# A change to a kernel

A Trainium2 kernel in Tile. Each change is traced through the code before it is run; then its result is given, and at the end why.

## The inputs

From the reference program:

~~~python
D_MODEL = 1024
BATCH = 1
SEQ = 2048
DEPTH = 1
N_MIXERS = 4
EPS = 1e-6
CONV_WIDTH = 31
HGRN_EXPAND = 128
HGRN_HEADS = D_MODEL // HGRN_EXPAND
HGRN_CHUNK = 64
POOL_WINDOWS = (2, 4, 8, 16)
POOL_GROUPS = len(POOL_WINDOWS)
POOL_DIM = D_MODEL // POOL_GROUPS
SB_HEADS = 16
SB_HEAD_DIM = D_MODEL // SB_HEADS
SB_BLOCK = 128
MOE_GROUPS = 4
MOE_EXPERTS_PER_GROUP = 8
MOE_EXPERTS = MOE_GROUPS * MOE_EXPERTS_PER_GROUP
MOE_TOP_K = 2
MOE_HIDDEN = D_MODEL // 2
MOE_BLOCK = 128
kernel_name = "hybrid_interleaved_conv_hgrn2_pool_stickbreak_hmoe"
_drawn_inputs = setup_inputs
def setup_inputs(seed: int = 0) -> dict:
    key = jax.random.key(seed)
    ks = iter(jax.random.split(key, 40))
    def nrm(shape, scale):
        return jax.random.normal(next(ks), shape, jnp.float32) * scale
    D = D_MODEL
    NA, NB, NC, ND = (_n_layers_of(m) for m in range(N_MIXERS))
    inv = D ** -0.5
    E, F = MOE_EXPERTS, MOE_HIDDEN
    return {
        "x": nrm((BATCH, SEQ, D), 1.0),
        "c": nrm((BATCH, D), 1.0),
        "ada_w": nrm((DEPTH, D, 6 * D), 0.5 * inv),
        "ada_b": nrm((DEPTH, 6 * D), 0.02),
        "norm_mix_g": 1.0 + nrm((DEPTH, D), 0.05),
        "norm_ffn_g": 1.0 + nrm((DEPTH, D), 0.05),
        "final_g": 1.0 + nrm((D,), 0.05),
        "conv_w_in": nrm((NA, D, 2 * D), inv),
        "conv_b_in": nrm((NA, 2 * D), 0.02),
        "conv_w_dw": nrm((NA, CONV_WIDTH, D), CONV_WIDTH ** -0.5),
        "conv_b_dw": nrm((NA, D), 0.02),
        "conv_ln_g": 1.0 + nrm((NA, D), 0.05),
        "conv_ln_b": nrm((NA, D), 0.02),
        "conv_w_out": nrm((NA, D, D), inv),
        "hgrn_w_in": nrm((NB, D, 4 * D), inv),
        "hgrn_lb_logits": nrm((DEPTH, D), 0.5),
        "hgrn_norm_g": 1.0 + nrm((NB, D), 0.05),
        "hgrn_w_out": nrm((NB, D, D), inv),
        "pool_w": nrm((NC, POOL_GROUPS, POOL_DIM, POOL_DIM), POOL_DIM ** -0.5),
        "pool_b": nrm((NC, D), 0.02),
        "pool_scale": 1.0 + nrm((NC, D), 0.1),
        "sb_w_qkv": nrm((ND, D, 3 * D), inv),
        "sb_w_out": nrm((ND, D, D), inv),
        "moe_w_rg": nrm((DEPTH, D, MOE_GROUPS), inv),
        "moe_b_rg": nrm((DEPTH, MOE_GROUPS), 0.01),
        "moe_w_re": nrm((DEPTH, D, E), inv),
        "moe_b_re": nrm((DEPTH, E), 0.01),
        "moe_w_gate": nrm((DEPTH, E, D, F), inv),
        "moe_w_up": nrm((DEPTH, E, D, F), inv),
        "moe_w_down": nrm((DEPTH, E, F, D), F ** -0.5),
    }
def setup_inputs(seed=0):
    import zlib
    import numpy as np
    out = dict(_drawn_inputs(seed))
    spreads = {}
    factors = {'ada_b': 2.886,
     'norm_mix_g': 4.592,
     'norm_ffn_g': 3.051,
     'conv_b_in': 8.0,
     'conv_b_dw': 7.935,
     'conv_ln_g': 4.365,
     'conv_ln_b': 8.0,
     'moe_b_rg': 8.0,
     'moe_b_re': 8.0}
    for name, (base, spread) in spreads.items():
        noise = np.random.default_rng([zlib.crc32(name.encode()), seed]).standard_normal(out[name].shape)
        drawn = base * np.exp(spread * noise) if base else spread * noise
        out[name] = __import__('jax').numpy.asarray(drawn.astype(out[name].dtype))
    for name, factor in factors.items():
        out[name] = (out[name] * factor).astype(out[name].dtype)
    return out
~~~

## The kernel

This version passes the check below. Parts that the changes do not touch are left out, as marked.

~~~python
import math
from contextlib import ExitStack
import concourse.bass as bass
import concourse.tile as tile
from concourse import mybir
from concourse._compat import with_exitstack
from concourse.bass import ds
F32 = mybir.dt.float32
F16 = mybir.dt.float16
F32R = mybir.dt.float32r
BF16 = mybir.dt.bfloat16
I32 = mybir.dt.int32
U32 = mybir.dt.uint32
AF = mybir.ActivationFunctionType
OP = mybir.AluOpType
AX = mybir.AxisListType
PSUM = bass.MemoryType.PSUM
DRAM = bass.MemoryType.DRAM
P = 128
T = 2048
D = 1024
KD = D // P
F = 512
KF = F // P
E = 32
OUT_ROWS = T + P
G = 4
EG = 8
NT = T // P
CH = 512
N = [512, 512, 512, 512]
NCH = len(N)
NS = NCH * KD
PIECES = [(c, 0, n) for c, n in enumerate(N)]
PIECES[-1:] = [(len(N) - 1, h * N[-1] // 2, N[-1] // 2) for h in range(2)]
T0 = [sum(N[:c]) for c in range(NCH)]
TPC = [n // P for n in N]
W = 31
HALO = W - 1
EPS = 1e-6
PROFILE = ([(3, 32), (3, 0), (2, 64), (2, 32), (2, 0), (1, 64), (1, 64)] + [(1, 32)] * 6 + [(1, 0)] * 9
           + [(0, 64)] * 8 + [(0, 32)] * 2)
EARLY = 2
EREST = PROFILE[0][1]
NEARLY = EARLY * 128 + EREST
NRB = T // P
NOV = T * 2 // P + E
LATE = 1
assert PROFILE[LATE][1] == 0
ORDER = [
# ... lines 51 to 56 left out
RAWB, HLB, TB, RPB = 6, 12, 12, 2
FIRSTL = 1
LASTU = 600
LATER = {0: 1, 1: 1, 2: 1}
TABS, XSA, WPRI, ALT = 9, 1, 1000, 2
FIRST = (6,)
MODS = [0, 0, 1, 0, 1, 1, 1, 1, 1, 1, 1, 0, 1, 1, 1, 1, 1, 1, 1, 1]
X1P, X1E, JT = 2000, 'prod', 'x1'
XRV = [0, 2, 4, 0]
PACE = [[0, 0, 1, 1, 1, 1, 2, 2], [0, 0, 1, 1, 1, 1, 2, 2], [1, 1, 1, 1, 2, 2, 0, 0]]
ROUTE = [0, 0, 1500, 1500, 1500]
FINISH = [1500, 0, 1500, 1500, 750]
SQV = 2
MOE_URGENT = 600
TAPS = [[(0, 18), (1, 16), (2, 13), (2, 13), (2, 13), (2, 13), (2, 13), (2, 13)],
# ... lines 72 to 74 left out
MAXQ = max(q for t in TAPS for q, _ in t)
RW = CH + 4 * (MAXQ - 1)
WPB, WRB, UPB = 8, 1, 4
TMPB = {"acc2": 2, "prod": 3, "x1": 2}
BANKS = {"po": 1, "pa": 1, "pg": 1, "tr": 2, "lg": 1, "acc": 1, "out": 1}
LAG_DW, LAG_LN, LAG_OUT = 1, 2, 3
DELAY = 1
AFT = (3, 4)
FIRST_AFTER = 2
URGENT = 1500
COLS = {}
# ... lines 86 to 90 left out
NCOLS = _n
class Ring:
    def __init__(s, pool, name, n, *a):
        s.pools, s.next = [pool(f"{name}{i}", 1, *a) for i in range(n)], 0
    def tile(s, shape, dt, name):
        s.next += 1
        return s.pools[(s.next - 1) % len(s.pools)].tile(shape, dt, tag="t", name=name)
@with_exitstack
def moe_kernel(ctx, tc, x, xT, cols, ada, fing, w_in, w_out, b_r, wgu, wd, out):
    nc = tc.nc
    V, S, Q = nc.vector, nc.scalar, nc.gpsimd
    const = ctx.enter_context(tc.tile_pool(name="const", bufs=1, reuse_waits="tile"))
    dram = ctx.enter_context(tc.tile_pool(name="dram", bufs=1, space=DRAM))
    x2acc = dram.tile([T + P, D], F32, name="x2acc")
    x1n_d = dram.tile([T, D], F32, name="x1n_d")
    wi_d = dram.tile([2, KD, 2, P, 4 * 256], F32, name="wi_d")
    wo_d = dram.tile([2, KD, P, D], F32, name="wo_d")
    g2_d = dram.tile([1, D], F32, name="g2_d")
    u_d = dram.tile([KD, P, HALO + T], F32, name="u_d")
    tab_d = dram.tile([E * P * NRB, 3], I32, name="tab_d")
    ov_d = dram.tile([NOV, 3], I32, name="ov_d")
    tabv = tab_d[:].rearrange("(e o b) c -> e o b c", o=P, b=NRB)
    p1 = ExitStack()
    def ct(shape, dt=F32, name=None):
        return const.tile(shape, dt, name=name)
    colt = ct([P, NCOLS], name="colt")
    with tc.high_priority(offset=3 * URGENT):
        nc.sync.dma_start(colt[:], cols)
    def col(name):
        a, b = COLS[name]
        return colt[:, a:b]
# ... lines 122 to 161 left out
    def pool(name, bufs=1, stack=None, **kw):
        return (stack or p1).enter_context(tc.tile_pool(name=name, bufs=bufs, reuse_waits="tile", **kw))
# ... lines 164 to 183 left out
    wr2 = c1.tile([P, KD, 64], F32, name="wr2")
    two = c1.tile([P, 36], F32, name="two")
    V.tensor_tensor(two[:], ident[:, :36], ident[:, 64:100], op=OP.add)
    halo = c0.tile([P, KD, HALO], F32, name="halo")
    V.memset(halo[:], 0.0)
    ent = c2.tile([P, NT, 2, 3], I32, name="ent")
    Q.iota(ent[:].rearrange("p i q c -> p i (q c)"), pattern=[[P, NT], [0, 6]], base=0, channel_multiplier=1)
    ini = c0.tile([P, NRB, 3], I32, name="ini")
    V.memset(ini[:].bitcast(F32), 0.0)
    Q.iota(ini[:, :, 1], pattern=[[0, NRB]], base=T, channel_multiplier=1)
    ebase = c2.tile([P, E], F32, name="ebase")
    V.tensor_scalar(ebase[:], iota_row[:, :E], float(P * NRB), None, op0=OP.mult)
    euler = c2.tile([P, 4 * (G + 1)], F32, name="euler")
    V.memset(euler[:], math.e)
    def urgent(offset=URGENT):
        return tc.high_priority(offset=offset)
    def group(name, slot):
        return grp[slot].tile([P, 4, D], F32, tag="grp", name=name)
    def bank(tag, name):
        return ps[tag].tile([P, 512], F32, tag=tag, name=name)
    def tmp(tag, name, shape=(P, 512), dt=F32):
        return sp[tag].tile(list(shape), dt, tag=tag, name=name)
    def raw(name, early):
        pool, tag = (zp, "zz") if early else (wr, name)
        return pool.tile([P, D], F32, tag=tag, name=name)
    def rsqrt(dst, src, n, scale, tag="ms"):
        m = sm.tile([P, 4], F32, tag=tag, name="ms")
        V.tensor_scalar(m[:, :n], src, scale, EPS, op0=OP.mult, op1=OP.add)
        Q.tensor_tensor(dst, m[:, :n], mhalf[:, :n], op=OP.pow)
    ca = c1.tile([P, KD, 32], F32, name="ca")
    sel = c1.tile([P, 1], F32, name="sel")
    with urgent(2 * URGENT):
        V.memset(ca[:], 0.0)
        S.activation(ca[:, :, 0], col("c"), AF.Silu)
        pi = c1.tile([P, 1], I32, name="pi32")
# ... lines 219 to 221 left out
    def mod_rows(n):
        if n < KD // 2:
            return [raw("adar", True)[:] for _ in range(2)]
        if n < KD - 2:
            if n == KD // 2:
                adag.append(group("adag", 1))
            return [adag[0][:, 2 * (n - KD // 2) + i, :] for i in range(2)]
        return [wp.tile([P, D], F32, tag="w", name="adar")[:] for _ in range(2)]
    adag = []
    def mod_pair(bs, early=None):
        with urgent():
            rs = [wp.tile([P, D], F32, tag="w", name="adar")[:] for _ in bs] if early is None else mod_rows(early)
# ... lines 234 to 241 left out
            mr = sm.tile([P, 2, P], F32, tag="modr", name="modr", bufs=1) if early is None else tmp("prod", "modr", (P, 2, P))
            S.activation(mr[:], pb[:, :2 * P].rearrange("p (i q) -> p i q", q=P), AF.Copy)
            for i, b in enumerate(bs):
                nc.tensor.matmul(pb[:, 2 * P + i:2 * P + i + 1], mr[:, i, :], sel[:], start=True, stop=True)
            if bs[1] == bs[0] + 1:
                V.tensor_tensor(modc[:, bs[0]:bs[0] + 2], pb[:, 2 * P:2 * P + 2], col("adab")[:, bs[0]:bs[0] + 2], op=OP.add)
# ... lines 248 to 251 left out
    def prep_load(c):
        xs = group("xs", c == 1)
        t0 = T0[c] // P
        if c == 1:
            with tc.issue_after(u_stores[XSA].ins):
                nc.sync.dma_start(xs[:, :TPC[c], :], x[T0[c]:T0[c] + N[c], :].rearrange("(i p) d -> p i d", p=P))
        elif c == 0:
            for i in range(TPC[c]):
                nc.sync.dma_start(xs[:, i, :], x[(t0 + i) * P:(t0 + i + 1) * P, :])
        else:
            nc.sync.dma_start(xs[:, :TPC[c], :], x[T0[c]:T0[c] + N[c], :].rearrange("(i p) d -> p i d", p=P))
        return xs
    def prep_norm(c, xs):
        with urgent():
            ss = sm.tile([P, 4], F32, tag="ss", name="ss")
            rs = sm.tile([P, 4], F32, tag="rs", name="rs")
# ... lines 268 to 271 left out
            for i in range(TPC[c]):
                if c == 0 and i % 2:
                    V.tensor_scalar(xs[:, i, :], xs[:, i, :], rs[:, i:i + 1], None, op0=OP.mult)
                else:
                    S.activation(xs[:, i, :], xs[:, i, :], AF.Copy, scale=rs[:, i:i + 1])
    def parts(a):
        return a.rearrange("p (i q) -> p i q", q=P)
    def split(v, h, l):
        S.activation(h, v, AF.Copy)
        V.tensor_tensor(l, v, h.bitcast(F32), op=OP.subtract)
    def prep_tr(c, xs, k):
        with urgent():
            n = N[c]
            pb = bank("tr", "xT")
            for i in range(TPC[c]):
                nc.tensor.transpose(pb[:, i * P:(i + 1) * P], xs[:, i, k * P:(k + 1) * P], ident[:])
            h = hp[f"hh{k}"].tile([P, CH], F32R, name="hh", tag="h")
            l = hp[f"hl{k}"].tile([P, CH], F32R, name="hl", tag="h")
            v = pb[:, :n]
            S.activation(v, v, AF.Identity, bias=modc[:, k:k + 1], scale=A1[:, k:k + 1])
            split(v, h[:, :n], l[:, :n])
            hT[k] = (h, l)
    def w_unit(c, src, dst, priority=WPRI, kept=0):
        with urgent(priority):
            h = wp.tile([P, D], F32R, tag="w", name="wh")
            l = wp.tile([P, D], F32R, tag="w", name="wl")
# ... lines 298 to 309 left out
    def gemm(po, w, xx, n):
        for k in range(KD):
            xh, xl = xx[k]
            wh, wl = (w[m][:, k * P:(k + 1) * P] if len(w) == 2 else w[2 * m + k // 4][:, k % 4 * P:(k % 4 + 1) * P]
                      for m in range(2))
            nc.tensor.matmul(po[:, :n], wh, xh[:, :n], start=(k == 0), stop=False)
            nc.tensor.matmul(po[:, :n], wh, xl[:, :n], start=False, stop=False)
            nc.tensor.matmul(po[:, :n], wl, xh[:, :n], start=False, stop=(k == KD - 1))
    def w_last(j):
        if j < KD // 2:
            return w_unit(NCH - 1, None, (wo_d[0, j], wo_d[1, j]), 1)
        w = []
        for m, tag in enumerate(("hh", "hl")):
            for h in range(2):
                t = hp[f"{tag}{2 * j + h - KD}"].tile([P, CH], F32R, name="wlast", tag="h")
                nc.sync.dma_start(t[:].bitcast(F32), wo_d[m, j][:, h * 512:(h + 1) * 512])
                w.append(t)
        return w
    u_stores = {}
    made = {}
    def w_units(c, j):
        return [w_unit(c, w_in[j, q], (wi_d[0, j, q], wi_d[1, j, q]), kept=LATER.get(j, 0)) for q in (1, 0)]
    def conv_in(c, j):
        n = N[c]
        u = up.tile([P, HALO + CH], F32, tag="u", name="u")
        uv = u[:, HALO:HALO + n]
        wg, wa = made.pop((c, j), None) or w_units(c, j)
        bg, ba = ("po", "lg") if c == 0 and j % 2 and j < ALT else ("pg", "pa")
        pg = bank(bg, "pg")
        gemm(pg, wg, hT, n)
        with urgent():
            S.activation(u[:, :HALO], halo[:, j, :], AF.Copy)
            S.activation(uv, pg[:, :n], AF.Tanh, bias=bh[:, 8 + j:9 + j], scale=0.5)
        pa = bank(ba, "pa")
        gemm(pa, wa, hT, n)
# ... lines 345 to 351 left out
    d32 = sm.tile([P, 32], F32, tag="d32", name="d32", bufs=1)
# ... lines 353 to 356 left out
    nc.scalar.dma_start(u_d[:, :, :HALO].rearrange("j p w -> p j w"), halo[:])
    rows = {}
    def pe_taps(c, j, acc):
        n = N[c]
        nq = TAPS[c][j][0]
        rw = n + 4 * (nq - 1)
        if c * KD + j == NS - 1:
            last = group("R", 0)[:].rearrange("p i d -> p (i d)")
            R = last[:, 4 * (D - RW):].rearrange("p (g w) -> p g w", g=4)
            Wd = last[:, 4 * (D - RW) - 128 * MAXQ:4 * (D - RW)].rearrange("p (q c) -> p q c", c=32)
        else:
            R = rp.tile([P, 4, RW], F32, tag="R", name="R")
            Wd = wdp.tile(shw, F32, tag="Wd", name="Wd")
        wj = col("w_pe")[:, j * 4 * MAXQ:(j + 1) * 4 * MAXQ]
        with urgent():
            Q.tensor_tensor(Wd[:, :, :], d32[:, None, :].to_broadcast(shw), wj[:, :, None].to_broadcast(shw), op=OP.mult)
            for s in range(4):
                rows[c * KD + j] = nc.sync.dma_start(R[32 * s:32 * s + 32, :, :rw],
                                  u_d[j][:, T0[c] + s:T0[c] + s + rw].rearrange("(g c) w -> c g w", g=4))
        for q in range(nq):
# ... lines 377 to 380 left out
    def dw(c, j, u):
        n = N[c]
        wdw = col("w_dw")[:, j * W:(j + 1) * W]
        acc = bank("pg" if c * KD + j == NS - 1 else "po" if c == 0 and j % 2 else "acc", "acc")[:, :n]
        if TAPS[c][j][0]:
            pe_taps(c, j, acc)
        t0 = 4 * TAPS[c][j][0]
        t1 = t0 + TAPS[c][j][1]
        acc2 = tmp("acc2", "acc2")
        first = None
        for m, k in enumerate(range(t1, W)):
            pr = tmp("prod", "prod")
            S.activation(pr[:, :n], u[:, k:k + n], AF.Copy, scale=wdw[:, k:k + 1])
            if m == 0:
                first = pr
            elif m == 1:
                Q.tensor_tensor(acc2[:, :n], first[:, :n], pr[:, :n], op=OP.add)
            else:
                Q.tensor_tensor(acc2[:, :n], acc2[:, :n], pr[:, :n], op=OP.add)
# ... lines 400 to 405 left out
        y = yp.tile([P, 512], F32, tag="y", name="y")
        V.scalar_tensor_tensor(y[:, :n], acc, col("b_dw")[:, j:j + 1], acc2[:, :n], op0=OP.add, op1=OP.add)
        return y
    def shared(c, kind, make):
        if (c, kind) not in kept:
            kept[c, kind] = make()
        return kept[c, kind]
    kept = {}
    def layer_norm(c, o, n, ys):
        with urgent():
            i0, ni = o // P, n // P
            mv = sm.tile([P, 4, 2], F32, tag="mv", name="mv")
            t = shared(c, "t", lambda: group("t", 0))
            for i in range(i0, i0 + ni):
                st = sm.tile([P, 2, 6], F32, tag="st", name="st")
                for h in range(2):
# ... lines 422 to 427 left out
                    V.bn_stats(st[:, h, :], th)
                V.bn_aggr(mv[:, i, :], st[:])
                rstd = sm.tile([P, 1], F32, tag="rstd", name="rstd")
                nmr = sm.tile([P, 1], F32, tag="nmr", name="nmr")
                rsqrt(rstd[:], mv[:, i, 1:2], 1, 1.0, "msl")
                V.scalar_tensor_tensor(nmr[:], mv[:, i, 0:1], -1.0, rstd[:], op0=OP.mult, op1=OP.mult)
                S.activation(t[:, i, :], t[:, i, :], AF.Identity, bias=nmr[:], scale=rstd[:])
            z = {}
            for k in range(KD):
# ... lines 437 to 439 left out
                zz = shared(c, f"z{k}", lambda: zp.tile([P, 2, CH], F32R, tag="zz", name="zz"))
                z[k] = (zz[:, 0, o:o + n], zz[:, 1, o:o + n])
                v = pb[:, :n]
                S.activation(v, v, AF.Silu, bias=col("ln_b")[:, k:k + 1], scale=col("ln_g")[:, k:k + 1])
                split(v, *z[k])
            return z
    def conv_out_tiles(c, o, n):
        if (c, o, n) == PIECES[-2]:
            xr = xq.tile([P, n // P, D], F32, name="xr")[:]
        else:
            xr = group("xr", 1)[:, :n // P, :]
        return xr, bank("lg" if o == 0 else "acc", "lg")
    def conv_out(c, o, n, j, z, xr, lg):
# ... lines 453 to 459 left out
        with urgent():
            V.scalar_tensor_tensor(x1[:, :n], po[:, :n], modc[:, 16 + j:17 + j], x1[:, :n], op0=OP.mult, op1=OP.add)
            pb = bank("pg" if end and j % 2 else "out", "x1_t")
            for i in range(n // P):
                nc.tensor.transpose(pb[:, i * P:(i + 1) * P], x1[:, i * P:(i + 1) * P], ident[:])
            if j < XRV[c]:
                V.tensor_copy(xr[:, :, j * P:(j + 1) * P], parts(pb[:, :n]))
            else:
                S.activation(xr[:, :, j * P:(j + 1) * P], parts(pb[:, :n]), AF.Copy)
            g = 64 * (j % 2)
            nc.tensor.matmul(lg[g:g + 64, :n], wr2[:, j, :], x1[:, :n], start=(j < 2), stop=(j >= KD - 2),
                             tile_position=(0, g))
    def finish(c, o, n, xr, lg):
# ... lines 473 to 475 left out
        ss = sm.tile([P, 4], F32, tag="ss", name="ss2")
        rs = sm.tile([P, 4], F32, tag="rs", name="rs2")
# ... lines 478 to 485 left out
        for i in range(ni):
            nc.tensor.matmul(pb[:, i * 36:(i + 1) * 36], ls[:, i * P:(i + 1) * P], two[:], start=True, stop=True)
        L = sm.tile([P, 4, 36], F32, tag="L", name="L")
        for i in range(ni):
# ... lines 490 to 497 left out
    def router_bank(c, o):
        return "acc" if c == NCH - 2 else "tr" if (c, o) == PIECES[-2][:2] else "out"
    def first_max(dst, src, mx, n, w):
        shp = [P, n, w]
        V.tensor_tensor(dst, src, mx[:, :, None].to_broadcast(shp), op=OP.is_equal)
        V.tensor_tensor(dst, dst, desc[:, None, EG - w:].to_broadcast(shp), op=OP.mult)
        m = sm.tile([P, 4], F32, tag="fm", name="fm")
        V.tensor_reduce(m[:, :n], dst, axis=AX.X, op=OP.max)
        V.tensor_tensor(dst, dst, m[:, :n, None].to_broadcast(shp), op=OP.is_equal)
    def routing(c, o, nt, L):
        n = nt // P
        L = L[:, :n, :]
        def st(shape, name, dt=F32):
            return rt4.tile(shape, dt, name=name, tag=name) if n == 4 else sm.tile(shape, dt, tag=name + "2", name=name, bufs=1)
# ... lines 512 to 527 left out
        M = st([P, 2, n, E], "M", BF16)
# ... lines 529 to 533 left out
        V.tensor_tensor(Ms[:], M[:, 0], M[:, 1], op=OP.add)
        return lambda: routing_end(c, o, n, L, st, vals, M, Ms)
    def routing_end(c, o, n, L, st, vals, M, Ms):
        i0 = (T0[c] + o) // P
        gm, v1, v2 = (vals[:, q, :] for q in range(3))
        pk = bank(router_bank(c, o), "pk")
        cp = sm.tile([P, E], BF16, tag="cp", name="cp")
        V.tensor_copy(cp[:], Cpre[:])
        for i in range(n):
            sl = slice(i * E, (i + 1) * E)
            nc.tensor.matmul(pk[:, sl], upper[:], Ms[:, i, :], start=True, stop=False)
            for q in range(i):
                nc.tensor.matmul(pk[:, sl], ones_bf[:], Ms[:, q, :], start=False, stop=False)
            nc.tensor.matmul(pk[:, sl], ones_bf[:], cp[:], start=False, stop=True)
        for i in range(n):
            V.tensor_tensor(Cpre[:], Cpre[:], Ms[:, i, :], op=OP.add)
# ... lines 550 to 574 left out
        for i in range(n):
            for q in range(2):
                d = Q.indirect_dma_start(out=tab_d[:, :], out_offset=bass.IndirectOffsetOnAxis(ap=hi[:, q, i:i + 1].bitcast(U32), axis=0),
                                         in_=ent[:, i0 + i, q, :], in_offset=None).ins
                end = len(writes) == 2 * n - 1
                for w in writes:
                    if end:
                        tc.add_manual_dep(d, w.name, sync, reason="all of the table's entries")
                    else:
                        tc.declare_no_dep(d, w.name, reason="other places of the table")
                if writes and not end:
                    tc.add_manual_dep(d, table_end[0].name, sync, reason="the table as it was")
# ... lines 587 to 589 left out
    def first_expert():
        with urgent():
            pc = bank("acc", "pcs")
            nc.tensor.matmul(pc[:, :E], ones_bf[:], Cpre[:], start=True, stop=True)
            k = sm.tile([P, 2, E], F32, tag="fk", name="fk", bufs=1)
            V.scalar_tensor_tensor(k[:, 0], pc[:, :E], float(E), iota_row[:, :E], op0=OP.mult, op1=OP.subtract)
            V.tensor_reduce(e0[:, 0:1], k[:, 0], axis=AX.X, op=OP.max)
            V.tensor_scalar(oh0[:], k[:, 0], e0[:, 0:1], None, op0=OP.is_equal)
            V.tensor_tensor(k[:, 1], oh0[:], iota_row[:, :E], op=OP.mult)
            V.tensor_reduce(e0[:, 1:2], k[:, 1], axis=AX.X, op=OP.add)
            V.tensor_copy(E0[:], e0[0:1, 1:2])
    def first_rows():
        with urgent():
            pc = bank("acc", "pcs")
            nc.tensor.matmul(pc[:, :E], ones_bf[:], Cpre[:], start=True, stop=True)
            k = sm.tile([P, 2, E], F32, tag="fk", name="fk", bufs=1)
            V.tensor_tensor(k[:, 0], oh0[:], pc[:, :E], op=OP.mult)
            V.tensor_reduce(e0[:, 0:1], k[:, 0], axis=AX.X, op=OP.add)
            d = sm.tile([P, 1 + EARLY], F32, tag="fd", name="fd", bufs=1)
# ... lines 609 to 613 left out
            ft = ep.tile([P, EARLY, 3], I32, name="fte")
            nc.sync.dma_start(ft[:], tabv[ds(e, 1), :, 0:EARLY, :].rearrange("e o b c -> (e o) b c"))
            rt = ep.tile([P, 3], I32, name="rte")
            small_rows(rt, e, EARLY, EREST)
            for b in range(-1, EARLY):
                m = P // EREST if b < 0 else 1
                t = rt if b < 0 else ft[:, b, :]
                xg = ep.tile([P, D // m], F32, name=f"xge{b + 1}")
                Q.indirect_dma_start(out=xg[:], out_offset=None, in_=x1n_d[:T0[-1], :].rearrange("t (m n) -> (t m) n", m=m),
                                     in_offset=bass.IndirectOffsetOnAxis(ap=t[:, 0:1].bitcast(U32), axis=0))
                early[b] = (t, xg)
            return e
    early = {}
    table_end = [None]
    sync = mybir.DependencyInfo(mybir.DependencyClass.Sync, mybir.DependencyReason.DATA)
    def small_rows(rt, e, b, rest):
        m = P // rest
        for g in range(m):
            nc.sync.dma_start(rt[g * rest:(g + 1) * rest, :], tabv[ds(e, 1), 0:rest, b, :].rearrange("e o c -> (e o) c"))
        V.tensor_scalar(rt[:, 0:2], rt[:, 0:2], float(m), pgrp[m][:], op0=OP.mult, op1=OP.add)
    wrv = col("w_r").rearrange("p (k n) -> p k n", k=KD)
    def mod_A2():
        V.scalar_tensor_tensor(A2[:], modc[:, 32:40], 1.0, col("gf"), op0=OP.add, op1=OP.mult)
        V.memset(wr2[:], 0.0)
        V.tensor_tensor(wr2[:, :, :36], wrv, A2[:, :, None].to_broadcast([P, KD, 36]), op=OP.mult)
    def mod_end():
        pc = bank("out", "pc")
        row = sm.tile([1, 2, 36], F32, tag="brt", name="brt", bufs=1)
        nc.sync.dma_start(row[:, 0], b_r)
        for k in range(KD):
            nc.tensor.matmul(pc[:1, :36], modc[:, 24 + k:25 + k], wrv[:, k, :], start=(k == 0), stop=(k == KD - 1))
        V.tensor_tensor(row[:, 1], pc[:1, :36], row[:, 0], op=OP.add)
        pc = bank("out", "pcb")
        nc.tensor.matmul(pc[:, :36], ones_f[0:1, :], row[:, 1], start=True, stop=True)
        V.tensor_copy(cst[:], pc[:, :36])
    def mod_g2():
        pb = bank("out", "g2t")
        nc.tensor.transpose(pb[:KD, :P], modc[:, 40:48], ident[:])
        g2 = sm.tile([KD, P], F32, tag="g2r", name="g2r", bufs=1)
        V.tensor_copy(g2[:], pb[:KD, :P])
        nc.scalar.dma_start(g2_d[:].rearrange("o (k p) -> (o k) p", p=P), g2[:])
        zt = tmp("x1", "zt")
        V.memset(zt[:], 0.0)
        for h in range(2):
            nc.scalar.dma_start(x2acc[T:T + P, h * 512:(h + 1) * 512], zt[:])
            nc.scalar.dma_start(out[T:T + P, h * 512:(h + 1) * 512], zt[:])
# ... lines 660 to 669 left out
    mods = [*range(16, 24), *range(32, 40), *range(24, 32), *range(40, 48)]
    us, ys, zs, outs, ends = {}, {}, {}, {}, []
    done = 0
    def begin(piece):
        c, o, n = piece
        zs[piece] = layer_norm(c, o, n, [ys[c * KD + k] for k in range(KD)])
        outs[piece] = conv_out_tiles(c, o, n)
    def part(piece, j):
        conv_out(*piece, j, zs[piece], *outs[piece])
        if j == KD - 1:
            n = PIECES.index(piece)
            with urgent(FINISH[n]):
                L = finish(*piece, *outs[piece])
            with urgent(ROUTE[n]):
                return routing(*piece, L)
    def parts_at(s):
        c, j = divmod(s - LAG_OUT, KD)
        if not 1 <= c < NCH:
            return []
        n = [sum(PACE[c - 1][:i]) for i in (j, j + 1)]
        return [(c - 1, q) for q in range(*n)]
    for s in range(NS + LAG_OUT):
# ... lines 692 to 715 left out
        while ends and (ends[0][0] <= s or s == NS + LAG_OUT - 1):
            f = ends.pop(0)[1]
            if f:
# ... lines 719 to 721 left out
                if done == FIRST_AFTER:
                    first_expert()
        for _ in range(MODS[s] if s < len(MODS) else 0):
            if mods:
                mod_pair((mods.pop(0), mods.pop(0)))
                if len(mods) == 16:
                    mod_A2()
                if len(mods) == 8:
                    with urgent():
                        mod_end()
# ... lines 732 to 734 left out
    ep = ctx.enter_context(tc.tile_pool(name="ep", bufs=1, side="right", reuse_waits="tile"))
    xq = pool("xq", side="right")
    with tc.issue_after(u_stores[NS - 1].ins), tc.issue_after(rows[NS - 1].ins):
        wlast = [w_last(j) for j in range(KD)]
    g2t = {m: ep.tile([P, D // m], F32, name=f"g2t{m}") for m in (1, 2, 4)}
    for m in g2t:
        w, n = P // m, D // m
        for q in range(m):
            nc.sync.dma_start(g2t[m][q * w:(q + 1) * w, :], g2_d[0:1, q * n:(q + 1) * n].to_broadcast([w, n]))
    first = first_rows()
    for piece in PIECES[NCH - 1:]:
        begin(piece)
# ... lines 747 to 755 left out
    tb = p2.enter_context(tc.tile_pool(name="tb", bufs=1, reuse_waits="tile"))
    def tt(shape, name, dt=F32):
        return tb.tile(shape, dt, name=name)
    used = [0]
    def pst(shape, name):
        used[0] += shape[1]
        return spare[:shape[0], used[0] - shape[1]:used[0]]
    io = iota_row[:E, :E]
    with tc.high_priority(offset=URGENT):
        pc = pst([E, E + 1], "pcnt")
        nc.tensor.matmul(pc[:, :E], ones_bf[:, :E], Cpre[:], start=True, stop=True)
        counts = nc.tensor.matmul(pc[:, E:], Cpre[:], ones_bf[:, 0:1], start=True, stop=True)
        cnt = tt([E, E + 1], "cnt")
        V.tensor_copy(cnt[:], pc)
# ... lines 770 to 778 left out
        pp = pst([E, E], "ppos")
        nc.tensor.matmul(pp, ones_bf[:E, :E], comp[:], start=True, stop=True)
        PM = tt([E, E], "PM")
        V.tensor_scalar(PM[:], pp, pcol[:E, :], None, op0=OP.is_equal)
# ... lines 783 to 787 left out
        pe = pst([1, E], "pe")
        sorted_ = nc.tensor.matmul(pe, ce[:, 1:2], ident[:E, :E], start=True, stop=True)
        V.tensor_copy(Ei[:], pe)
    nfull, cap, rest = (prof[:, q:q + 1] for q in range(3))
# ... lines 792 to 801 left out
    po = pst([E, 1], "povs")
    nc.tensor.matmul(po, upper[:E, :E], novb[:], start=True, stop=True)
    V.tensor_copy(nov[:, 1:2], po)
    V.tensor_tensor(nov[:, 2:3], nov[:, 0:1], nov[:, 1:2], op=OP.add)
# ... lines 806 to 817 left out
    pv = pst([1, 3 * NOV + 1], "pov")
    nc.tensor.matmul(pv, ones_f[:, 0:1], ov[:], start=True, stop=True)
    ovi = tt([1, 3 * NOV], "ovi", I32)
    V.tensor_copy(ovi[:], pv[:, :3 * NOV])
    V.tensor_copy(n_ovt[:], pv[:, 3 * NOV:])
    Q.dma_start(ov_d[:].rearrange("(o n) c -> o c n", o=1), ovi[:].rearrange("p (c n) -> p c n", c=3),
                allow_slow_non_contiguous=True)
    p2.close()
    last_bank.close()
    p3 = ExitStack()
    xg = Ring(pool, "xg", 4, p3)
    xg.next = 1
    xr = pool("xr", 1, p3)
    xp = pool("xp", 2, p3)
    xt = pool("xt", 2, p3)
    rw = pool("rw", RAWB, p3)
    hl = [pool(f"wx{n}", 1, p3) for n in range(HLB)]
    ps_g = p3.enter_context(tc.tile_pool(name="ps_g", bufs=3, space=PSUM, reuse_waits="tile"))
    ps_x = p3.enter_context(tc.tile_pool(name="ps_x", bufs=3, space=PSUM, reuse_waits="tile"))
    ps_d = p3.enter_context(tc.tile_pool(name="ps_d", bufs=2, space=PSUM, reuse_waits="tile"))
    es, tix = {0: first}, {}
    loads, scattered, added = [], [], []
    def after_sums(d, n):
        for o in added[n][1] if len(added) >= -n else []:
            tc.add_manual_dep(d, o.name, sync, reason="the sums as they were")
    def number(p):
        if p not in es:
            with tc.issue_after(loads[-1].ins):
                es[p] = nc.sync.value_load(Ei[0:1, p:p + 1], min_val=0, max_val=E - 1)
        return es[p]
    def load_table(p):
        nf, rest = PROFILE[p]
        ft = rt = None
        if nf:
            ft = xr.tile([P, 4, 3], I32, tag="ft", name="ft", bufs=TB)
            if p:
                nc.sync.dma_start(ft[:, :nf, :], tabv[ds(number(p), 1), :, 0:nf, :].rearrange("e o b c -> (e o) b c"))
            else:
                for b in range(EARLY, nf):
                    for o, c, n in ((0, b, EREST), (P - EREST, b + 1, 0)):
                        nc.sync.dma_start(ft[o:o + (P - EREST if n else EREST), b, :],
                                          tabv[ds(number(p), 1), n:(P if n else EREST), c, :].rearrange("e o c -> (e o) c"))
        if p and rest:
            rt = xr.tile([P, 3], I32, tag="rt", name="rt", bufs=TB)
            small_rows(rt, number(p), nf, rest)
        tix[p] = ft, rt
    def load_expert(p, tiles=range(6)):
        e = number(p)
        raws, parts = ws.setdefault(p, ([], []))
        for n in tiles:
            src, o = (wgu, n * 2048) if n < 4 else (wd, (n - 4) * 2048)
            r = rw.tile([P, 2048], F32, tag="raw", name="wraw")
            with tc.high_priority(offset=0 if len(ws) > 1 else 3 * URGENT):
                loads.append(nc.sync.dma_start(r[:], src[ds(e, 1), :, o:o + 2048].rearrange("o p n -> (o p) n")))
            raws.append((r,))
            if p is not None and PROFILE[p][0]:
                h = hl[2 * n].tile([P, 2048], F32R, tag="hl", name="wh")
                l = hl[2 * n + 1].tile([P, 2048], F32R, tag="hl", name="wl")
                for q in range(2):
                    o = slice(q * 1024, (q + 1) * 1024)
                    S.activation(h[:, o], r[:, o], AF.Copy)
                    (Q if len(ws) == 1 and n % 3 == 2 else V).tensor_tensor(l[:, o], r[:, o], h[:, o].bitcast(F32), op=OP.subtract)
                parts.append((h, l))
    class Step:
        def __init__(s, p, b, m, split=None):
            s.p, s.b, s.m, s.split = p, b, m, m == 1 if split is None else split
            s.w = P // m
            s.n = D // m
        def entry(s, t):
            s.gi, s.si, s.gate = (t[:, q:q + 1].bitcast(F32 if q == 2 else U32) for q in range(3))
        def gather(s):
            if s.p == 0 and s.b in early:
                t, s.xg = early[s.b]
                s.entry(t)
                return
            if s.p not in tix:
                load_table(s.p)
            ft, rt = tix[s.p]
            t = ft[:, s.b, :] if s.split else rt
            s.entry(t)
            s.fetch()
        def fetch(s):
            s.xg = xg.tile([P, D], F32, name="xg")
            Q.indirect_dma_start(out=s.xg[:, :s.n], out_offset=None, in_=x1n_d[:].rearrange("t (m n) -> (t m) n", m=s.m),
                                 in_offset=bass.IndirectOffsetOnAxis(ap=s.gi, axis=0))
        def x_tr(s):
            m, nk = s.m, KD // s.m
            s.xh = xt.tile([P, KD, P], F32R if s.split else F32, tag="xh", name="xh")
            if s.split:
                s.xl = xt.tile([P, KD, P], F32R, tag="xl", name="xl")
            for k0 in range(0, nk, 4):
                nq = min(4, nk)
                ps = ps_x.tile([P, 4, P], F32, tag="x", name="psx")
                for q in range(nq):
                    nc.tensor.transpose(ps[:, q, :], s.xg[:, (k0 + q) * P:(k0 + q + 1) * P], ident[:])
                sl = slice(k0, k0 + nq)
                if m == 1:
                    for q in range(nq):
                        k = k0 + q
                        S.activation(ps[:, q, :], ps[:, q, :], AF.Identity, bias=modc[:, 24 + k:25 + k],
                                     scale=A2[:, k:k + 1])
                else:
                    v = ps[:, :nq, :].rearrange("p q (g t) -> p q g t", g=m)
                    shp = [P, nq, m, s.w]
                    def pk(a):
                        return a.rearrange("p (g q) -> p q g", g=m)[:, :, :, None].to_broadcast(shp)
                    V.tensor_tensor(v, v, pk(A2[:]), op=OP.mult)
                    dst = s.xh[:, sl, :].rearrange("p q (g t) -> p q g t", g=m)
                    V.tensor_tensor(dst, v, pk(modc[:, 24:32]), op=OP.add)
                if m == 1:
                    S.activation(s.xh[:, sl, :], ps[:, :nq, :], AF.Copy)
                if s.split:
                    V.tensor_tensor(s.xl[:, sl, :], ps[:, :nq, :], s.xh[:, sl, :].bitcast(F32), op=OP.subtract)
        def products(s, outs, parts, ws, k, nk, first, last):
            m, w, n = s.m, s.w, s.n
            per = nk // m
            q, g = k % per, k // per
            st = [t[:, q, g * w:(g + 1) * w] for t in parts]
            pairs = [(0, 0), (1, 0), (0, 1)] if s.split else [(0, 0)]
            for x, y in pairs:
                a, z = first and (x, y) == (0, 0), last and (x, y) == pairs[-1]
                for o in range(max(2, m)):
                    c = n if m > 1 else 512
                    mv = ws[y][:, (k % 2) * D + o * c:(k % 2) * D + (o + 1) * c]
                    if m == 1:
                        nc.tensor.matmul(outs[o][:], st[x], mv, start=a, stop=z)
                    else:
                        nc.tensor.matmul(outs[0][o * w:(o + 1) * w, :n], st[x], mv, start=a, stop=z,
                                         tile_position=(0, o * w))
        def gate_up(s, ks):
            if 0 in ks:
                s.pg = [ps_g.tile([P, 512], F32, tag="g", name="pg") for _ in range(2 if s.m == 1 else 1)]
            parts = (s.xh, s.xl) if s.split else (s.xh,)
            for k in ks:
                s.products(s.pg, parts, ws[s.p][s.split][k // 2], k, KD, k == 0, k == KD - 1)
        def act(s):
            s.hid = xp.tile([P, F], F32, tag="sg", name="sg")
            w = min(2, 4 // s.m)
            for i, ps in enumerate(s.pg):
                v = ps[:, :w * 256].rearrange("p (q a n) -> p q a n", a=2, n=P)
                o = s.hid[:, i * 256:i * 256 + w * P].rearrange("p (q n) -> p q n", n=P)
                S.activation(o, v[:, :, 0, :], AF.Silu)
                V.scalar_tensor_tensor(o, v[:, :, 1, :], s.gate, o, op0=OP.mult, op1=OP.mult)
        def hid_tr(s):
            nk = KF // s.m
            ps = ps_x.tile([P, KF, P], F32, tag="x", name="psh")
            for q in range(nk):
                nc.tensor.transpose(ps[:, q, :], s.hid[:, q * P:(q + 1) * P], ident[:])
            s.hh = xp.tile([P, KF, P], F32R if s.split else F32, tag="hh", name="hidh")
            S.activation(s.hh[:, :nk, :], ps[:, :nk, :], AF.Copy)
            if s.split:
                s.hlo = xp.tile([P, KF, P], F32R, tag="hlo", name="hidl")
                V.tensor_tensor(s.hlo[:, :nk, :], ps[:, :nk, :], s.hh[:, :nk, :].bitcast(F32), op=OP.subtract)
        def down(s):
            ys = xp.tile([P, D], F32, tag="ys", name="ys")
            n = min(512, s.n)
            outs = [ps_d.tile([P, 512], F32, tag="d", name="pd") for _ in range(2 if s.m == 1 else 1)]
            parts = (s.hh, s.hlo) if s.split else (s.hh,)
            for k in range(KF):
                s.products(outs, parts, ws[s.p][s.split][4 + k // 2], k, KF, k == 0, k == KF - 1)
            with tc.high_priority(offset=MOE_URGENT):
                for i, ps in enumerate(outs):
                    sl = slice(i * n, (i + 1) * n)
                    V.tensor_tensor(ys[:, sl], ps[:, :n], g2t[s.m][:, sl], op=OP.mult)
            s.ys = ys
            if s.p != LATE:
                d = Q.indirect_dma_start(out=x2acc[:].rearrange("t (m n) -> (t m) n", m=s.m),
                                         out_offset=bass.IndirectOffsetOnAxis(ap=s.si, axis=0),
                                         in_=ys[:, :s.n], in_offset=None, compute_op=OP.add).ins
                if not added or added[-1][0] != s.p:
                    added.append((s.p, []))
                for o in added[-1][1]:
                    tc.declare_no_dep(d, o.name, reason="other rows")
                after_sums(d, -2)
                added[-1][1].append(d)
        def norm(s):
            xa = xg.tile([P, D], F32, name="xa")
            at = bass.IndirectOffsetOnAxis(ap=s.si, axis=0)
            after_sums(Q.indirect_dma_start(out=xa[:], out_offset=None, in_=x2acc[:, :], in_offset=at).ins, -1)
            V.tensor_tensor(s.ys[:], s.ys[:], xa[:], op=OP.add)
            final(xa[:], s.ys[:])
            d = Q.indirect_dma_start(out=out[:, :], out_offset=at, in_=xa[:], in_offset=None)
            for o in scattered:
                tc.declare_no_dep(d.ins, o.ins.name, reason="other rows")
            scattered.append(d)
    steps = []
    for p, b in ORDER:
        steps.append(Step(p, b, 1 if b >= 0 else P // PROFILE[p][1]))
    ws = {}
    def start(s):
        if s.p not in ws:
            load_expert(s.p)
        with tc.high_priority(offset=MOE_URGENT):
            s.x_tr()
    def ahead(n):
        if n < len(steps):
            with tc.high_priority(offset=MOE_URGENT):
                steps[n].gather()
    def further_blocks():
        n_ov = nc.values_load(n_ovt[0:1, 0:1], min_val=0, max_val=NOV)
        with tc.For_i(0, n_ov, 1) as i:
            et = xr.tile([1, 3], I32, tag="et", name="et", bufs=1)
            nc.sync.dma_start(et[:], ov_d[ds(i, 1), :])
            thr = xr.tile([P, 1], I32, tag="thr", name="thr", bufs=1)
            nc.sync.dma_start(thr[:], ov_d[ds(i, 1), 2:3].to_broadcast([P, 1]))
            e = nc.sync.value_load(et[0:1, 0:1], min_val=0, max_val=E - 1)
            eb = nc.sync.value_load(et[0:1, 1:2], min_val=0, max_val=NRB - 1)
            ix = xr.tile([P, 3], I32, tag="ix", name="ix", bufs=1)
            nc.sync.dma_start(ix[:], tabv[ds(e, 1), :, ds(eb, 1), :].rearrange("e o b c -> (e o) (b c)"))
            on = xr.tile([P, 3], F32, tag="on", name="on", bufs=1)
            V.tensor_scalar(on[:, 2:3], pcol[:], float(T), None, op0=OP.add)
            V.tensor_copy(on[:, 0:1], thr[:])
            V.tensor_tensor(on[:, 0:1], pcol[:], on[:, 0:1], op=OP.is_ge)
            V.tensor_copy(on[:, 1:2], ix[:, 1:2])
            V.tensor_scalar(on[:, 1:2], on[:, 1:2], on[:, 2:3], on[:, 0:1], op0=OP.subtract, op1=OP.mult)
            V.tensor_tensor(on[:, 1:2], on[:, 1:2], on[:, 2:3], op=OP.add)
            V.tensor_copy(ix[:, 1:2], on[:, 1:2])
            V.tensor_tensor(ix[:, 2:3].bitcast(F32), ix[:, 2:3].bitcast(F32), on[:, 0:1], op=OP.mult)
            es[None] = e
            s = Step(None, 0, 1, False)
            s.entry(ix)
            s.fetch()
            s.x_tr()
            load_expert(None)
            s.gate_up(range(KD))
            s.act()
            s.hid_tr()
            s.down()
    def final(dst, src):
        ss = xr.tile([P, 1], F32, tag="ss", name="ss", bufs=4)
        S.activation(dst, src, AF.Square, accum_out=ss[:])
        V.tensor_scalar(ss[:], ss[:], 1.0 / D, EPS, op0=OP.mult, op1=OP.add)
        Q.tensor_tensor(ss[:], ss[:], mhalf[:, 0:1], op=OP.pow)
        V.scalar_tensor_tensor(dst, src, ss[:], fg[:], op0=OP.mult, op1=OP.mult)
    def final_norm():
        for i in range(NT):
            t = rw.tile([P, 2048], F32, tag="raw", name="ft")
            after_sums(nc.sync.dma_start(t[:, :D], x2acc[i * P:(i + 1) * P, :]).ins, -1)
            final(t[:, D:], t[:, :D])
            nc.scalar.dma_start(out[i * P:(i + 1) * P, :], t[:, D:])
    new = next(n for n, s in enumerate(steps) if s.p)
    ahead(0)
    ahead(1)
    start(steps[0])
    late = []
    for n in range(len(steps) + 1):
        s = steps[n] if n < len(steps) else None
        t = steps[n - 1] if n > 0 else None
        after = {AFT[0]: counts, AFT[1]: sorted_}
        if s:
            with tc.issue_after(after[2 * n].ins) if 2 * n in after else ExitStack():
                s.gate_up(range(0, 4))
        if t:
            with tc.high_priority(offset=MOE_URGENT):
                t.hid_tr()
        if s:
            with tc.issue_after(after[2 * n + 1].ins) if 2 * n + 1 in after else ExitStack():
                s.gate_up(range(4, 8))
            with tc.high_priority(offset=MOE_URGENT):
                s.act()
            if n + 1 == new:
                load_expert(steps[new].p, range(FIRSTL))
                ahead(new)
                load_expert(steps[new].p, range(FIRSTL, 6))
            if n + 2 != new:
                ahead(n + 2)
            if n + 1 < len(steps):
                start(steps[n + 1])
        if t:
            t.down()
            if t.p == LATE:
                late.append(t)
        if n == 8:
            fg = early[0][1]
            nc.sync.dma_start(fg[:], fing.to_broadcast([P, D]))
        if s and s.p == LATE and s.b == 0:
            further_blocks()
            final_norm()
        for q in late[:-1] if n < len(steps) else list(late):
            with tc.high_priority(offset=LASTU if q is late[-1] else 0):
                q.norm()
            late.remove(q)
    p3.close()
def host_layout(inputs):
    import numpy as np
    f = lambda n: np.asarray(inputs[n])
    c = np.ascontiguousarray
    def colv(v):
        return v.reshape(-1, P).T
# ... lines 1107 to 1119 left out
    return {
# ... lines 1121 to 1127 left out
        "b_r": c(np.concatenate([f("moe_b_rg")[0], f("moe_b_re")[0]]).reshape(1, 36)),
        "wgu": c(np.stack([f("moe_w_gate")[0].reshape(E, KD, P, KF, P), f("moe_w_up")[0].reshape(E, KD, P, KF, P)], axis=4)
                 .transpose(0, 2, 1, 3, 4, 5).reshape(E, P, KD * 2 * F)),
        "wd": c(f("moe_w_down")[0].reshape(E, KF, P, D).transpose(0, 2, 1, 3).reshape(E, P, KF * D)),
    }
_INS = ["x", "xT", "cols", "ada", "fing", "w_in", "w_out", "b_r", "wgu", "wd"]
def kernel(**inputs):
# ... lines 1135 to 1140 left out
    for name in _INS:
        a = host[name]
        arrays[f"in_{name}"] = a
        args.append(nc.dram_tensor(f"in_{name}", a.shape, mybir.dt.from_np(a.dtype), kind="ExternalInput").ap())
    out = nc.dram_tensor("out_0", (OUT_ROWS, D), F32, kind="ExternalOutput").ap()
    with tile.TileContext(nc, schedule_with_timeline_sim=True) as tc:
        moe_kernel(tc, *args, out)
    r = run_bass_kernel_spmd(nc, [arrays], core_ids=[0])
    return np.asarray(r.results[0]["out_0"])[:T].reshape(1, T, D)
~~~

## The check

Each version is built for the chip and then run in the instruction-level simulator with its race detector on. The run must end, and the outputs must be finite and agree with the reference within bounds. A version can fail by a data race, a semaphore race, a deadlock, NaN or inf, wrong values, a read of memory that it has not written, or a refusal by the build. The simulator fills memory that was never written with NaN and refuses most reads of bytes that still belong to an earlier tile. Tile gives a tile its slot at its first write; tiles of one tag take their slots in the order in which the code first writes them, while other ready work may be reordered; a deadlock over slots is found when the kernel is built. The race detector takes semaphore waits and drains, with what follows from them, as order. Queue order serves between TensorE's matmuls and transposes, except in the row-tile case below; on another engine it does not order a compute instruction's write after an earlier compute instruction's read, whatever the distance. It also counts as data races, when nothing orders them, two engines on one PSUM bank and 32-partition quadrant, reads included; two matmuls from different row tiles of one tiling mode into one bank and quadrant; and two Pool instructions in which different Q7 cores both read or both write the same 16 partitions, the cores being counted from each operand's start partition. A wait on an engine's compute instruction covers its earlier compute instructions. Most reads of SBUF or PSUM bytes last written under another tensor's name are refused, padding included.

## Change 1, to the kernel above

~~~diff
--- before.py
+++ after.py
@@ -928,7 +928,8 @@
                     S.activation(s.xh[:, sl, :], ps[:, :nq, :], AF.Copy)
                 if s.split:
                     V.tensor_tensor(s.xl[:, sl, :], ps[:, :nq, :], s.xh[:, sl, :].bitcast(F32), op=OP.subtract)
-        def products(s, outs, parts, ws, k, nk, first, last):
+        def products(s, outs, parts, ws, k, nk, first, last, at=None):
+            at = (k % 2) * D if at is None else at
             m, w, n = s.m, s.w, s.n
             per = nk // m
             q, g = k % per, k // per
@@ -938,7 +939,7 @@
                 a, z = first and (x, y) == (0, 0), last and (x, y) == pairs[-1]
                 for o in range(max(2, m)):
                     c = n if m > 1 else 512
-                    mv = ws[y][:, (k % 2) * D + o * c:(k % 2) * D + (o + 1) * c]
+                    mv = ws[y][:, at + o * c:at + (o + 1) * c]
                     if m == 1:
                         nc.tensor.matmul(outs[o][:], st[x], mv, start=a, stop=z)
                     else:
@@ -968,13 +969,14 @@
             if s.split:
                 s.hlo = xp.tile([P, KF, P], F32R, tag="hlo", name="hidl")
                 V.tensor_tensor(s.hlo[:, :nk, :], ps[:, :nk, :], s.hh[:, :nk, :].bitcast(F32), op=OP.subtract)
-        def down(s):
+        def down(s, row=None):
             ys = xp.tile([P, D], F32, tag="ys", name="ys")
             n = min(512, s.n)
             outs = [ps_d.tile([P, 512], F32, tag="d", name="pd") for _ in range(2 if s.m == 1 else 1)]
             parts = (s.hh, s.hlo) if s.split else (s.hh,)
             for k in range(KF):
-                s.products(outs, parts, ws[s.p][s.split][4 + k // 2], k, KF, k == 0, k == KF - 1)
+                w, at = (row(k), 0) if row else (ws[s.p][s.split][4 + k // 2], None)
+                s.products(outs, parts, w, k, KF, k == 0, k == KF - 1, at)
             with tc.high_priority(offset=MOE_URGENT):
                 for i, ps in enumerate(outs):
                     sl = slice(i * n, (i + 1) * n)
@@ -1004,11 +1006,12 @@
     for p, b in ORDER:
         steps.append(Step(p, b, 1 if b >= 0 else P // PROFILE[p][1]))
     ws = {}
-    def start(s):
+    def start(s, rows=True):
         if s.p not in ws:
-            load_expert(s.p)
-        with tc.high_priority(offset=MOE_URGENT):
-            s.x_tr()
+            load_expert(s.p, range(6 if rows else 4))
+        if rows:
+            with tc.high_priority(offset=MOE_URGENT):
+                s.x_tr()
     def ahead(n):
         if n < len(steps):
             with tc.high_priority(offset=MOE_URGENT):
@@ -1033,16 +1036,20 @@
             V.tensor_tensor(on[:, 1:2], on[:, 1:2], on[:, 2:3], op=OP.add)
             V.tensor_copy(ix[:, 1:2], on[:, 1:2])
             V.tensor_tensor(ix[:, 2:3].bitcast(F32), ix[:, 2:3].bitcast(F32), on[:, 0:1], op=OP.mult)
-            es[None] = e
             s = Step(None, 0, 1, False)
             s.entry(ix)
             s.fetch()
             s.x_tr()
-            load_expert(None)
-            s.gate_up(range(KD))
+            def row(w, k):
+                r = xg.pools[xg.next % len(xg.pools)].tile([P, D], F32, tag="t", name="wrow")
+                nc.sync.dma_start(r[:], w[ds(e, 1), :, k * D:(k + 1) * D].rearrange("o p n -> (o p) n"))
+                return r
+            s.pg = [ps_g.tile([P, 512], F32, tag="g", name="pg") for _ in range(2)]
+            for k in range(KD):
+                s.products(s.pg, (s.xh,), (row(wgu, k),), k, KD, k == 0, k == KD - 1, 0)
             s.act()
             s.hid_tr()
-            s.down()
+            s.down(lambda k: (row(wd, k),))
     def final(dst, src):
         ss = xr.tile([P, 1], F32, tag="ss", name="ss", bufs=4)
         S.activation(dst, src, AF.Square, accum_out=ss[:])
@@ -1056,6 +1063,7 @@
             final(t[:, D:], t[:, :D])
             nc.scalar.dma_start(out[i * P:(i + 1) * P, :], t[:, D:])
     new = next(n for n, s in enumerate(steps) if s.p)
+    LOOP = new
     ahead(0)
     ahead(1)
     start(steps[0])
@@ -1082,16 +1090,19 @@
             if n + 2 != new:
                 ahead(n + 2)
             if n + 1 < len(steps):
-                start(steps[n + 1])
+                start(steps[n + 1], n != LOOP)
         if t:
             t.down()
             if t.p == LATE:
                 late.append(t)
+        if n == LOOP:
+            further_blocks()
+            load_expert(steps[n + 1].p, range(4, 6))
+            start(steps[n + 1])
         if n == 8:
             fg = early[0][1]
             nc.sync.dma_start(fg[:], fing.to_broadcast([P, D]))
         if s and s.p == LATE and s.b == 0:
-            further_blocks()
             final_norm()
         for q in late[:-1] if n < len(steps) else list(late):
             with tc.high_priority(offset=LASTU if q is late[-1] else 0):
~~~

### Trace

1. The hunks in order:
   - `products`: new `at`, a column offset into the weight tile; the default stays `(k % 2) * D`.
   - `down`: optional `row(k)`, which supplies a `[P, D]` tile with `at = 0`; PSUM tag `d`.
   - `start(s, rows=True)`: with False it loads weight tiles 0..3 only and skips `x_tr`.
   - `further_blocks`: `es[None]` and `load_expert(None)` go. Twelve row loads into one `xg` pool, tag `t`, replace six `raw` tiles; `s.pg` is built inline.
   - Main loop: `LOOP = new`. The dynamic loop moves from the first LATE step to step `new`, followed by weight tiles 4..5 and `start(steps[n + 1])`. `final_norm()` stays where it was.

2. Addresses of the row loads. The old gate/up operand for k was raw tile `k // 2` (source column `n * 2048`) at offset `(k % 2) * 1024`, so source column 1024k. The new one is `w[ds(e, 1), :, k * D:(k + 1) * D]`. At k=0 that is 0..1023, at k=3 it is 3072..4095 (old: tile 1 offset 1024, also 3072), at k=7 it is 7168..8191 of 8192. For `wd`, k=0..3 covers 0..4095, matching the old `(n - 4) * 2048` plus the half. Equal bytes.

3. Operands of the new matmuls. `Step(None, 0, 1, False)` gives m=1, w=128, n=1024, `pairs = [(0, 0)]`. For o=0,1, `mv = ws[y][:, at + o * c:at + (o + 1) * c]` with c=512 covers columns 0..1023 of the row tile. `ws` is the one-element tuple `(row(wgu, k),)`, so `ws[0]` is the tile. Both operands are F32, as with the former `raws`. Each output is 512 fp32, one PSUM bank, which the Trainium skill gives as the limit of one matmul. Start is true at k=0 and stop at k=7 (k=3 in `down`). The name `w` in `down` holds `(row(k), 0)[0]`, again a tuple. `ws[s.p]` with key None would fail, but the conditional evaluates it only when `row` is absent, and the loop passes a lambda.

4. Is `es[None]` still needed? Its reader was `number(None)` inside `load_expert(None)`, now gone. `row` uses `e` directly, a value loaded on `nc.sync`, and issues on `nc.sync`. `loads` no longer receives loop instructions, so a later `number(p)` hooks `loads[-1]` outside the loop. Nothing reads the removed entry.

5. Which ring slot does `row` take, and is a live gather there? `xg.next = 1` at first. `early` covers b=-1,0,1 of expert 0, so b=2 takes pool 1 if the hidden ORDER holds the four steps PROFILE suggests. Then `ahead(new)` takes pool 2, `ahead(new + 1)` pool 3 (both at n=new-1), and `ahead(new + 2)` pool 0 at n=new. In the loop `s.fetch()` takes pool 1 and leaves `next` pointing at pool 2. `row` uses pool 2 without advancing. Pool 2 held the rows of steps[new], whose `x_tr` ran in `start` at n=new-1. Pools 3 and 0 hold the two waiting gathers and are untouched. Pool 1 held expert 0's b=2 rows, transposed before then. The relation also holds without absolute numbers: rows share the slot four allocations back.

6. Rotation inside the loop: first trip, row k=0 is written by DMA and read by two matmuls. Row k=1 is a new tile in the same bufs=1 pool, so its DMA waits for the release of k=0. Middle, k=4: the same. Last, `down` k=3: its matmuls end the last tile. None of these tiles must outlive the next allocation, because each `row` call is immediately followed by its `products`. The next iteration starts over past the back-edge barrier. No slot cycle here.

7. Could work traced before the loop need a slot freed only after it? Steps[new] has done `gate_up` and `act`, but its `hid_tr` and `down` come at n=new+1. Its weight tiles 4,5 therefore stay live across the loop. `start(steps[n + 1], n != LOOP)` loads only 0..3. In the unsplit case `raw` has six buffers: 2 live, 4 new, and the four were released by `gate_up` of steps[new]. In the split case `hl[0..7]` are likewise free, while `hl[8..11]` are written only by the post-loop `load_expert(..., range(4, 6))`. Row loads avoid `raw`, which would be full. This closes on the deferred tiles.

8. What if steps[new+1] has the same expert as steps[new]? ORDER is left out. Then `start(..., False)` loads nothing and the post-loop call appends a second copy of tiles 4,5. Indices 4 and 5 of `raws` and `parts` still name the first copies, with the same values. The new copies wait for the old ones' last readers, which lie in the same region after the loop, as next-expert preloads already do. Redundant rather than wrong, though the slot schedule cannot be verified from the printed lines.

9. Other tiles across the loop. `sg` has 2 buffers: the hid of steps[new] in one, the loop's in the other. `hh` and `ys` have 2, with steps[new-1]'s `t.down()` before the loop. Tag `g` has 3 banks, and both banks of steps[new] were read by `act`; the loop takes 2. Tag `d` has 2, evacuated after `t.down()`. Tag `x` has 3. `xh` of steps[new+1] is not yet made. Eight PSUM banks as before.

10. Sums in `x2acc`. At the loop, `added[-1]` is expert 0's, since all its blocks have been downed if `new` ends it. The loop's add appends `(None, [d])` and `after_sums(d, -2)` waits for expert 0's adds. The adds of steps[new] append a new entry, and -2 is then the loop's d. Later experts chain on from it. `final_norm` and `norm` use -1, now the last ordinary expert, whose `t.down()` precedes `final_norm()` in the same trip. Is a dependency from outside onto a loop instruction new? No: `norm` and `final_norm` formerly named the loop's add directly through -1. With zero trips too, the old chain required the same link.

11. Inputs of the moved loop. `n_ovt`, `ov_d` and the table are written in the code traced before `p3`. `modc`, `A2`, `g2t[1]` and `pcol` also precede it. `counts` and `sorted_` are tied to n=1 and n=2, and affect order only. `fg` is set at n==8 but read only by `final`, outside the loop. `x1n_d` is complete once the last piece is finished; other gathers of p≥1 read it in full too.

12. After the loop, `load_expert(steps[n + 1].p, range(4, 6))` extends `raws` to indices 4,5 before any `down`, and `start` finds the expert in `ws` and runs `x_tr` on its gathered rows. At n=new+1, `gate_up` reads that `xh`. `ahead(new + 3)` takes the row loads' pool, released by the rows. A narrow gather writes `[:, :n]` and `x_tr` reads only nk·128 = n columns.

13. Weighing: the offsets match, live slots were left alone, the deferred loads remove the one visible slot cycle, and the add chain stays linked. The riskiest new access is the row DMA into pool `xg.next % 4`, closed by the already issued `x_tr` of steps[new]. The remaining risk is the hidden ORDER and the build's handling of tiles live across the loop. The forecast is a pass.

Verdict before the run: it passes the check (chance of passing: 80 in 100).

### Result

The version passed the check.

## Why change 1 passed

A near version deadlocked:

~~~text
DeadlockException: Deadlock detected!
Tile wraw_8943 (needed by I-8944, InstDMACopy from kernel.py::871) is waiting for a slot of tag 'raw' of pool 'rw' (bufs=6); all of that tag's slots are held by wraw_8828, wraw_8830, wraw_8935, wraw_8937, wraw_8939, wraw_8941.
If the tiles on a line above must be live at the same time, raise bufs= for their tag or give some of them another tag.
  line 1156, in kernel: with tile.TileContext(nc, schedule_with_timeline_sim=True) as tc:
~~~

From that version to this one:

~~~diff
--- before.py
+++ after.py
@@ -1009,5 +1009,5 @@
     def start(s, rows=True):
         if s.p not in ws:
-            load_expert(s.p)
+            load_expert(s.p, range(6 if rows else 4))
         if rows:
             with tc.high_priority(offset=MOE_URGENT):
@@ -1098,4 +1098,5 @@
         if n == LOOP:
             further_blocks()
+            load_expert(steps[n + 1].p, range(4, 6))
             start(steps[n + 1])
         if n == 8:
~~~

The easiest place to break is the `raw` tag, which has six slots (`RAWB` is 6). When `further_blocks()` is reached at `n == LOOP`, `steps[new]` has done its `gate_up` and `act`. Its `down` comes in the next trip, after the loop, so its weight tiles 4 and 5 stay live across it.

`start(steps[n + 1], n != LOOP)` therefore runs `load_expert(s.p, range(6 if rows else 4))`. Two live tiles plus four new ones fill the six slots exactly. Tiles 4 and 5 of the next expert are loaded after the loop by `load_expert(steps[n + 1].p, range(4, 6))`, where `t.down()` can free slots for them.

The near version called `load_expert(s.p)`, with all six tiles, before the loop. Its message lists six holders: wraw_8828 and wraw_8830, likely the two kept for `down`, and wraw_8935 to wraw_8941, likely the first four of the next expert. The fifth, wraw_8943, waits for a slot, and the readers that would free one, the `down` of `steps[new]` and the `gate_up` of `steps[new + 1]`, both come after the loop. The language states that a dynamic block is scheduled as one unit for `If`; that the same holds for `For_i` is likely here. The slot rule itself comes from the message.

The row loads in the loop use an `xg` pool, so they add nothing to `raw`; that pool's slot belonged to rows already transposed.

On a chip. No chip run of this version is shown, and a pass in the simulator leaves that open.

The trace in hindsight. Step 7 decided it: "2 live, 4 new" is the near version's list of holders, with the fifth tile refused.

Step 9 says "both banks of steps[new] were read by `act`". Within each of the two groups the held `wraw` ids lie two apart, which leaves no room for `hl` conversions, so `steps[new]` likely has no full block. It then has one `pg` bank, and the `g` tag is looser than stated.

Step 8's doubt is settled for this place: fresh `wraw` tiles were loaded, so `steps[new + 1]` has another expert and no second copy arises. Steps 5 and 8 rested on the left-out `ORDER`. The pass also settles, in the build, the slots of the tiles across the loop and, in the simulator, the add chain on the paths that ran.

To carry over. When a dynamic loop is moved between a preload and the consumer that frees the preload's slots, then for a tag that the loop itself does not use, count the tiles live across the loop plus those loaded before it against the tag's bufs, and leave the rest until after the loop or raise bufs.
